# A change to a kernel

A Trainium2 kernel in raw Bass. Each change is traced through the code before it is run; then its result is given, and at the end why.

## The inputs

From the reference program:

~~~python
D_MODEL = 1024
BATCH = 1
SEQ = 256
DEPTH = 2
DEC_BATCH = 1
DEC_SEQ = 64
PAST_LEN = 128
CHUNK = 64
H_A = 4
DK_A = 128
DV_A = 128
CONV_W = 4
H_B = 4
DH_B = 64
BAND_CHUNKS = 8
REL_CLIP = 128
H_C = 4
DK_C = 64
DV_C = 64
ROPE_BASE = 10000.0
D_FF = 2816
EPS = 1e-6
NEG_INF = -1e30
MIX_A = H_A * DV_A
MIX_B = H_B * DH_B
MIX_C = H_C * DV_C
MIX = MIX_A + MIX_B + MIX_C
CONV_DIM = 2 * H_A * DK_A + H_A * DV_A
BAND = BAND_CHUNKS * CHUNK
IN_SIZES = (CONV_DIM, MIX_A, H_A, H_A, MIX_B, MIX_B, MIX_B, H_C * DK_C, H_C * DK_C, MIX_C, MIX_C)
IN_COLS = sum(IN_SIZES)
kernel_name = "hybrid_streaming_encoder_step"
_drawn_inputs = setup_inputs
def setup_inputs(seed: int = 0) -> dict:
    key = jax.random.key(seed)
    ks = jax.random.split(key, 32)
    f32 = jnp.float32
    nrm = lambda k, shape, scale: jax.random.normal(k, shape, f32) * scale
    band_len = min(BAND, PAST_LEN)
    dt = jnp.exp(jax.random.uniform(ks[20], (DEPTH, H_A), f32, math.log(1e-3), math.log(1e-1)))
    return {
        "x_prompt": nrm(ks[0], (BATCH, SEQ, D_MODEL), 1.0),
        "x_sample": nrm(ks[1], (DEC_BATCH, DEC_SEQ, D_MODEL), 1.0),
        "state_gdn": nrm(ks[2], (DEPTH, DEC_BATCH, H_A, DK_A, DV_A), DK_A ** -0.5),
        "state_conv": nrm(ks[3], (DEPTH, DEC_BATCH, CONV_W - 1, CONV_DIM), 1.0),
        "cache_band_k": nrm(ks[4], (DEPTH, DEC_BATCH, band_len, H_B, DH_B), 1.0),
        "cache_band_v": nrm(ks[5], (DEPTH, DEC_BATCH, band_len, H_B, DH_B), 1.0),
        "state_ret": nrm(ks[6], (DEPTH, DEC_BATCH, H_C, DK_C, DV_C), 0.5),
        "norm_ffn1": 1.0 + nrm(ks[7], (DEPTH, D_MODEL), 0.02),
        "w_ffn1_gate": nrm(ks[8], (DEPTH, D_MODEL, D_FF), D_MODEL ** -0.5),
        "w_ffn1_up": nrm(ks[9], (DEPTH, D_MODEL, D_FF), D_MODEL ** -0.5),
        "w_ffn1_down": nrm(ks[10], (DEPTH, D_FF, D_MODEL), D_FF ** -0.5),
        "norm_mix": 1.0 + nrm(ks[11], (DEPTH, D_MODEL), 0.02),
        "w_in": nrm(ks[12], (DEPTH, D_MODEL, IN_COLS), D_MODEL ** -0.5),
        "conv_w": nrm(ks[13], (DEPTH, CONV_W, CONV_DIM), CONV_W ** -0.5),
        "a_log": jnp.log(jax.random.uniform(ks[14], (DEPTH, H_A), f32, 1.0, 16.0)),
        "dt_bias": dt + jnp.log(-jnp.expm1(-dt)),
        "gdn_norm": 1.0 + nrm(ks[15], (DEPTH, DV_A), 0.02),
        "rel_bias": nrm(ks[16], (DEPTH, H_B, 2 * REL_CLIP + 1), 0.1),
        "w_out": nrm(ks[17], (DEPTH, MIX, D_MODEL), MIX ** -0.5),
        "norm_ffn2": 1.0 + nrm(ks[18], (DEPTH, D_MODEL), 0.02),
        "w_ffn2_gate": nrm(ks[19], (DEPTH, D_MODEL, D_FF), D_MODEL ** -0.5),
        "w_ffn2_up": nrm(ks[21], (DEPTH, D_MODEL, D_FF), D_MODEL ** -0.5),
        "w_ffn2_down": nrm(ks[22], (DEPTH, D_FF, D_MODEL), D_FF ** -0.5),
        "norm_final": 1.0 + nrm(ks[23], (D_MODEL,), 0.02),
    }
def setup_inputs(seed=0):
    import zlib
    import numpy as np
    out = dict(_drawn_inputs(seed))
    spreads = {}
    factors = {'norm_ffn1': 3.756,
     'gdn_norm': 22.617,
     'rel_bias': 23.104,
     'norm_ffn2': 5.332,
     'norm_final': 8.48,
     'cache_band_k': 3.996,
     'cache_band_v': 3.036}
    for name, (base, spread) in spreads.items():
        noise = np.random.default_rng([zlib.crc32(name.encode()), seed]).standard_normal(out[name].shape)
        drawn = base * np.exp(spread * noise) if base else spread * noise
        out[name] = jnp.asarray(drawn.astype(out[name].dtype))
    for name, factor in factors.items():
        out[name] = (out[name] * factor).astype(out[name].dtype)
    return out
~~~

## The kernel

This version passes the check below. Parts that the changes do not touch are left out, as marked.

~~~python
from contextlib import ExitStack
import math
import numpy as np
import concourse.bass as bass
from concourse import mybir
F32 = mybir.dt.float32
F32R = mybir.dt.float32r
ACT = mybir.ActivationFunctionType
ALU = mybir.AluOpType
AX_X = mybir.AxisListType.X
P = 128
DEPTH, D_MODEL, D_FF = 2, 1024, 2816
SEQ, DEC = 256, 64
T = SEQ + DEC
PAST = 128
EPS = 1e-6
NEG = -1e30
KD = D_MODEL // P
KF = D_FF // P
NJ = KF // 2
H = 4
CONV_W, CONV_DIM = 4, 1536
CB = CONV_DIM // P
IN_COLS = 3848
TAIL0 = 2048
REL = 257
PAD = CONV_W - 1
UPW = PAD + SEQ + PAD + DEC
CW = UPW - PAD
TILES = [(0, 0, 128), (128, 128, 128), (256, 256 + PAD, 64)]
LN_EXP = "natural_log_exp_and_others"
RAW, SPLIT = 4, 2
SLOT = 2048
DOWN_K = KF // 2
U_FFN = 2 * NJ + 2 * KD
U_FFN1, U_IN, U_OUT, U_FFN2 = 0, U_FFN, U_FFN + 16, U_FFN + 20
UNITS = 2 * U_FFN + 20
assert UNITS % RAW == 0
R_F1, R_MIX, R_F2, R_CONV, R_GDN, R_STATE, R_FINAL = 0, 8, 16, 24, 72, 73, 109
NPAR = 117
BUFFERS = ("vb", "kt", "aT", "Vt", "U", "Us", "Vn", "Ysb", "lm")
PAR_LOADS = 8
FIRST_CONSTS = 2 * P + 2
IN_UNITS = ([("conv", i, 256 * i) for i in range(4)] + [("tail", 0, TAIL0)]
            + [("conv", i, 256 * i) for i in (4, 5)]
            + [("kb", 0, 2312), ("qb", 0, 2056), ("vb", 0, 2568), ("z", 0, 1536), ("z", 1, 1792),
               ("qc", 0, 2824), ("kc", 0, 3080), ("vc", 0, 3336), ("gc", 0, 3592)])
CONV_UNIT = [0, 1, 2, 3, 5, 6]
LEVELS = {t: [s for s in (2, 4, 8, 16, 32, 64) if s < L] for t, (_, _, L) in enumerate(TILES)}
def weave(a, b):
    out, done = [], 0
    for i, x in enumerate(a):
        out.append(x)
        while done < len(b) and done * len(a) < (i + 1) * len(b):
            out.append(b[done])
            done += 1
    return out + b[done:]
def unit_steps(*ns):
    steps = []
    for n in ns:
        steps += [("part", n, i) for i in range(2 if IN_UNITS[n][0] == "tail" else 4)]
        if n < 15:
            steps += [("hi", n + 2), ("lo", n + 2)]
        steps += [("out", n)]
    return steps
def mix_steps():
    def levels(t):
        return [[("Y", t, s), ("Z", t, s)] for s in LEVELS[t]]
# ... lines 69 to 86 left out
    z_unit, heads = unit_steps(11), []
# ... lines 88 to 99 left out
STEPS = mix_steps()
SPLIT_ORDER = (4, 5, 0, 1, 2, 3, 6, 7)
NO_BANK = ("hi", "lo", "part", "out", "conv", "silu", "sq", "exps", "gates", "zs", "gs", "split",
           "project")
PER_TILE = ("vt", "D", "Bb", "G", "QK", "kt", "T1", "Y", "Z", "kS", "vn", "o", "Su", "on", "btok", "ctok", "cqk", "oC",
            "R")
def small_uses():
    yield ("stat", 0)
    for s in STEPS:
        if s[0] == "Z":
            yield ("Zt",) + s[1:]
            if s[2] != LEVELS[s[1]][-1]:
                yield s
        elif s[0] not in NO_BANK:
            yield s
    yield ("stat", 1)
    yield ("stat", 2)
NORMED = [s for s in STEPS if s[0] in ("on", "cv")]
LEVEL_DONE = {s[1:]: i + 1 for i, s in enumerate(s for s in STEPS if s[0] == "Z" and s[2] != LEVELS[s[1]][-1])}
assert STEPS.index(("bkc",)) < min(STEPS.index(("kS", 2)), STEPS.index(("oC", 2)))
assert STEPS.index(("oB", H - 1)) < STEPS.index(("out", 12))
SQ0, SQ_OUT = (0, 12), 8
ADD0, ADD_OUT = (0, KD), KD - 2
STORES = 10
USE = {key: (i % 4, i // 4) for i, key in enumerate(small_uses())}
def constants():
    i = np.arange(P)
    f = np.float32
    parts = {}
# ... lines 129 to 131 left out
    parts["qscale"] = np.full((P, 1), -0.5 * math.log(128.0), f)
    parts["utri"] = (i[:, None] <= i[None, :]).astype(f)
    parts["future"] = np.where(i[:, None] <= i[None, :], 0, NEG).astype(f)
    for s in (1, 2, 4, 8, 16, 32, 64):
        j, q = i[:, None], i[None, :]
        parts[f"level{s}"] = ((j // (2 * s) == q // (2 * s)) & (j // s % 2 == 0) & (q // s % 2 == 1)).astype(f)
    rot = np.zeros((P, P), f)
    for m in range(P):
        if m % 64 < 32:
# ... lines 141 to 145 left out
    half = 32
# ... lines 147 to 157 left out
    for L in (128, 64):
# ... lines 159 to 165 left out
def build(nc, x_prompt, x_sample, state_gdn, state_conv, cache_k, cache_v, state_ret, norm_ffn1, w_g1, w_u1, w_d1,
          norm_mix, w_in, conv_w, a_log, dt_bias, gdn_norm, rel_bias, w_out, norm_ffn2, w_g2, w_u2, w_d2,
          norm_final, consts, y_prompt, y_sample, p_gdn, p_conv, p_k, p_v, p_ret, s_gdn, s_conv, s_k, s_v, s_ret):
    _, CAT = constants()
    ctx = ExitStack()
    with ctx:
        def sb(name, shape, dt=F32):
            return ctx.enter_context(nc.sbuf_tensor(name, shape, dt))
        def sem(name):
            return ctx.enter_context(nc.semaphore(name))
        bias_copies = nc.dram_tensor("bias_copies", (P, H, 384), F32, kind="Internal")
# ... lines 177 to 195 left out
        with ExitStack() as ffn:
            act_hi = ffn.enter_context(nc.sbuf_tensor("act_hi", [P, KF, T], F32R))
            act_lo = ffn.enter_context(nc.sbuf_tensor("act_lo", [P, KF, T], F32R))
            gs = ffn.enter_context(nc.sbuf_tensor("gs", [P, 2, T], F32))
            prod = ffn.enter_context(nc.sbuf_tensor("prod", [P, 2, T], F32))
        with ExitStack() as ends:
            tok = ends.enter_context(nc.sbuf_tensor("tok", [P, 3, D_MODEL], F32))
            parrow = ends.enter_context(nc.sbuf_tensor("parrow", [NPAR, DEPTH, P], F32))
        with ExitStack() as shared:
            up = shared.enter_context(nc.sbuf_tensor("up", [P, 4, UPW], F32))
        with ExitStack() as shared:
            z = shared.enter_context(nc.sbuf_tensor("z", [P, 4, T], F32))
# ... lines 208 to 217 left out
        GX, AX, RX, G, BETA, ND, ED, NBE = range(8)
        rn = sb("rn", [P, 2, CW])
        edl = sb("edl", [P, 3, H])
        def square(buf, at=0, n=P):
            return buf.rearrange("p h l -> p (h l)")[:, at:at + H * n].rearrange("p (h l) -> p h l", h=H)
        B = []
        for t in range(2):
            names = "vb kt aT Vt U Us Vn" + (" Ysb lm" if t else "")
            B.append({n: sb(f"{n}{t}", [P, H, P])[:, :, :] for n in names.split()})
        B[0]["lm"], B[0]["Ysb"] = square(tmp[:, 0:4, :]), square(tmp[:, 0:4, :], H * P)
        half = H * DEC
        B.append(dict(U=square(B[1]["U"], 0, DEC), Us=square(B[1]["U"], half, DEC), Vn=square(B[1]["Us"], 0, DEC),
                      Ysb=square(B[1]["Us"], half, DEC), lm=square(B[1]["lm"], 0, DEC),
                      aT=square(B[1]["lm"], half, DEC), vb=B[1]["Vn"], kt=B[1]["Ysb"], Vt=square(rn[:, :, :], 0, DEC)))
        eD = square(tmp[:, 6:8, :])
        vn = B[0]["U"]
        osq, rno = (B[0][n].rearrange("p h l -> p (h l)") for n in ("Us", "Vn"))
# ... lines 235 to 247 left out
        psum = ctx.enter_context(nc.psum_tensor("psum", [P, 8, 512], F32))
        def C(name, rows=P, cols=None):
            at, n = CAT[name]
            return cst[0:rows, at:at + (cols or n)]
# ... lines 252 to 265 left out
        arrived = sem("arrived")
        names = ("gate_silu product act_hi_done act_lo_done x_updated sq_done squares_added rstd_done hf_done hh_done hl_done "
                 "unit_out conv_done last_kept pads_zero silu_done sq2_done rn_done qk_normed gates_in gates_act gates_done spread ed_done "
                 "eD_done lm_done tri_done level_done qs_done z_done gc_done gn_done gated maxima exps probs "
                 "rope_done upper_half qd_done oc_sq bias_masked opening act_step dve_step pool_step").split()
        S = {n: sem(n) for n in names}
        filled = [sem(f"filled{i}") for i in range(4)]
# ... lines 273 to 280 left out
        x_in = sem("x_in")
        def small(key):
            return psum[:, 4 + USE[key][0], :]
        def open_bank(pe, key):
            k, n = USE[key]
            if n:
                pe.wait_ge(drained[k], n)
        def fill(ins, key):
            ins.then_inc(filled[USE[key][0]], 1)
        def wait_filled(eng, key):
            k, n = USE[key]
            eng.wait_ge(filled[k], n + 1)
        def wait_drained(eng, key):
            k, n = USE[key]
            eng.wait_ge(drained[k], n + 1)
        class Engine:
            def __init__(self, eng, step):
                self.eng, self.step, self.counts = eng, step, {}
            def do(self, ins, name=None):
                name = name or self.step
                self.counts[name] = self.counts.get(name, 0) + 1
                ins.then_inc(S[name], 1)
                self.eng.wait_ge(S[name], self.counts[name])
            def drain(self, ins, key):
                k, n = USE[key]
                ins.then_inc(drained[k], 1)
                self.eng.wait_ge(drained[k], n + 1)
            def do_at(self, ins, s, value):
                ins.then_inc(s, 1)
                self.eng.wait_ge(s, value)
        def in_turn(eng, first, blocks, last, body):
            for n in range(first):
                body(n, 0)
            assert (blocks - first - last) % 2 == 0
            with eng.Fori(0, (blocks - first - last) // 2) as i:
                body(first, i)
                body(first + 1, i)
            for n in range(blocks - last, blocks):
                body(n, 0)
        def tap(b, j):
            return par[:, R_CONV + j * CB + b:R_CONV + j * CB + b + 1]
        block = ctx.enter_context(nc.Block())
        @block.sync
        def _(sp):
            def load(layer, u, i, src):
                sp.wait_ge(lo_done, layer * UNITS + 4 * i + u + 1)
                n = src.shape[1] * src.shape[2]
                dst = raw[:, u % RAW, 0:n].rearrange("p (k c) -> p k c", k=src.shape[1])
                sp.dma_start(dst, src).then_inc(landed[u % RAW], 16)
            def view(w, layer, row0, rows, col, cols):
                return w[bass.ds(layer, 1), row0:row0 + rows, bass.ds(col, cols)].rearrange(
                    "a (k p) c -> p (a k) c", p=P)
            def ffn_units(layer, u0, wg, wu, wd):
                def gate_up(j, i):
                    u = u0 + 2 * j
                    load(layer, u, i, view(wg, layer, 0, D_MODEL, (2 * i + j) * 256, 256))
                    load(layer, u + 1, i, view(wu, layer, 0, D_MODEL, (2 * i + j) * 256, 256))
                def down(b, i):
                    u = u0 + 2 * NJ + 2 * b
                    for r in range(2):
                        load(layer, u + r, i, view(wd, layer, r * DOWN_K * P, DOWN_K * P, (2 * i + b) * P, P))
                in_turn(sp, 1, NJ, 0, gate_up)
                in_turn(sp, 2, KD, 2, down)
# ... lines 344 to 354 left out
        def _(pool):
# ... lines 356 to 359 left out
            def idle(n):
                return pool.tensor_tensor(spare[:, n:n + 1], C("eps"), C("eps"), ALU.add)
            pool.wait_ge(first_load, 64)
            def low_parts(norm, me):
                for k in range(KD):
                    pool.wait_ge(S["hh_done"], norm * KD + k + 1)
                    me.do(pool.tensor_tensor(hl[:, k, :], tmp[:, k, 0:T], hh[:, k, :].bitcast(F32), ALU.subtract), "hl_done")
            def add_squares(f, me):
                def add(n, i):
                    if 0 < n < KD - 1:
                        pool.wait_ge(S["sq_done"], SQ0[f] + 2 * i + n + 1)
                        block = tmp[:, bass.ds(2 * i + n, 1), 0:T].rearrange("p a t -> p (a t)")
                        me.do_at(pool.tensor_tensor(tmp[:, 0, 0:T], tmp[:, 0, 0:T], block, ALU.add), S["squares_added"],
                                 ADD0[f] + 2 * i + n)
                in_turn(pool, 2, KD, 2, add)
            with pool.Fori(0, DEPTH) as layer:
# ... lines 376 to 382 left out
                for w, dst in ((a_log, ea), (dt_bias, dtb)):
                    pool.dma_start(dst[:, :], w[bass.ds(layer, 1)].to_broadcast([P, H])).then_inc(gate_loaded, 16)
                pool.dma_start(sS[:, :, :], state_gdn[bass.ds(layer, 1)].rearrange("a e h k v -> k (a e h) v")
                               ).then_inc(state_loaded, 16)
# ... lines 387 to 409 left out
                def store(dst, src):
                    nonlocal stores
                    pool.dma_start(dst, src).then_inc(stored, 16)
                    stores += 16
                one = bass.ds(layer, 1)
                for step in STEPS:
                    if step[0] == "D":
                        t = step[1]
                        L = TILES[t][2]
                        ug, bi = B[t]["Us"], B[t]["Vn"]
                        pool.wait_ge(S["gates_done"], 1)
                        if t == 2:
                            wait_drained(pool, ("Zt", 1, LEVELS[1][-1]))
                        for h in range(H):
                            me.do(pool.tensor_scalar(ug[0:L, h, 0:L], C("utri", L, L), gt[0:L, G, t, h:h + 1], None,
                                                     ALU.mult))
                            me.do(pool.tensor_scalar(bi[0:L, h, 0:L], C("ident", L, L), gt[0:L, BETA, t, h:h + 1],
                                                     None, ALU.mult), "spread" if h == H - 1 else None)
# ... lines 428 to 467 left out
            for t in range(3):
# ... lines 469 to 471 left out
                else:
                    pool.dma_start(y_sample[0], tok[0:DEC, 2, :]).then_inc(S["y_stored"], 16)
            pool.wait_ge(S["y_stored"], 48)
        @block.tensor
        def _(pe):
            def products(layer, u, i, nk, nb, hi, lo, banks, k0=0, start=True, stop=True, before=None):
                pe.wait_ge(lo_done, layer * UNITS + 4 * i + u + 1 + RAW)
                s, width = u % SPLIT, nb * P
# ... lines 480 to 490 left out
            def input_ready(norm):
                return lambda k: pe.wait_ge(S["hl_done"], norm * KD + k + 1)
            def ffn_products(layer, u0, f, norm):
                def gate_up(n, i):
                    u = u0 + 2 * n
                    if n:
                        pe.wait_ge(S["gate_silu"], NJ * f + 2 * i + n)
                    products(layer, u, i, KD, 2, hh, hl, (0, 1), before=None if n else input_ready(norm))
                    if n:
                        pe.wait_ge(S["product"], NJ * f + 2 * i + n)
                    products(layer, u + 1, i, KD, 2, hh, hl, (2, 3))
                def act_ready(k0):
                    return lambda k: pe.wait_ge(S["act_lo_done"], NJ * f + (k0 + k) // 2 + 1)
                def down(n, i):
                    u = u0 + 2 * NJ + 2 * n
                    if n == 0:
                        pe.wait_ge(S["gate_silu"], NJ * f + NJ)
                    if n >= 2:
                        pe.wait_ge(S["x_updated"], SQ0[f] + 2 * i + n - 1)
                    products(layer, u, i, DOWN_K, 1, act_hi, act_lo, (n % 2,), stop=False,
                             before=None if n else act_ready(0))
                    products(layer, u + 1, i, DOWN_K, 1, act_hi, act_lo, (n % 2,), k0=DOWN_K, start=False,
                             before=None if n else act_ready(DOWN_K))
# ... lines 514 to 520 left out
                fill(pe.matmul(small(stat)[:, 0:T], C("ones"), tmp[:, KD - 1, 0:T], start=False, stop=True), stat)
            def heads(key, L, width, lhs, rhs):
                bank = small(key)
                for h in range(H):
                    mm = pe.matmul(bank[0:L, h * width:(h + 1) * width], lhs(h), rhs(h), start=True, stop=True)
                fill(mm, key)
            def turn(out, src):
                n = src.shape[0]
                return pe.transpose(out, src, C("ident", n, n))
# ... lines 530 to 539 left out
            for n in range(DEPTH):
                turn(psum[:, 5 + n, 0:NPAR], parrow[:, n, :]).then_inc(par_turned, 1)
            with pe.Fori(0, DEPTH) as layer:
                pe.drain().then_inc(arrived, 1)
                pe.wait_ge(layer_open, layer + 1)
                ffn_products(layer, U_FFN1, 0, 0)
                for step in STEPS:
# ... lines 547 to 580 left out
                            mm.then_inc(unit_used, 1)
                    if kind in NO_BANK:
                        continue
                    if kind != "Z":
                        open_bank(pe, step)
                        bank = small(step)
                    if kind in PER_TILE:
                        c0, p0, L = TILES[t]
                        vb, kt, aT, Vt, U, Us, Vn, Ysb, lm = map(B[t].get, BUFFERS)
                        ug, bi = Us, Vn
                        q = lambda h: qkv[:, h, p0:p0 + L]
                        k = lambda h: qkv[:, H + h, p0:p0 + L]
                        state, rstate = (pS, pR) if t < 2 else (sS, sR)
# ... lines 594 to 630 left out
                    elif kind == "T1":
                        pe.wait_ge(S["tri_done"], t + 1)
                        for h in range(H):
                            mm = turn(bank[0:L, h * L:(h + 1) * L], Vt[0:L, h, 0:L])
                        fill(mm, step)
                    elif kind == "Y":
                        s = step[2]
                        if s == LEVELS[t][0]:
                            wait_drained(pe, ("T1", t))
                        else:
                            pe.wait_ge(S["level_done"], LEVEL_DONE[t, s // 2])
                            wait_drained(pe, ("Zt", t, s // 2))
                            wait_drained(pe, ("Z", t, s // 2))
                        heads(step, L, L, lambda h: Us[0:L, h, 0:L], lambda h: Vn[0:L, h, 0:L])
                    elif kind == "Z":
                        s = step[2]
                        wait_drained(pe, ("Y", t, s))
                        open_bank(pe, ("Zt", t, s))
                        heads(("Zt", t, s), L, L, lambda h: Ysb[0:L, h, 0:L], lambda h: Vt[0:L, h, 0:L])
                        if s != LEVELS[t][-1]:
                            open_bank(pe, step)
                            heads(step, L, L, lambda h: Vt[0:L, h, 0:L], lambda h: Ysb[0:L, h, 0:L])
                    elif kind == "kS":
                        heads(step, L, P, k, lambda h: state[:, h, :])
                    elif kind == "vn":
                        wait_drained(pe, ("Zt", t, LEVELS[t][-1]))
                        wait_drained(pe, ("kS", t) if t else ("vt", t))
                        heads(step, L, P, lambda h: Vt[0:L, h, 0:L], lambda h: vb[0:L, h, :])
                    elif kind == "o":
                        wait_drained(pe, ("vn", t))
                        if t:
                            pe.wait_ge(S["qs_done"], t)
                        for h in range(H):
                            if t:
# ... lines 665 to 668 left out
                    elif kind == "Su":
                        wait_drained(pe, ("kt", t))
                        heads(step, P, P, lambda h: kt[0:L, h, :], lambda h: vn[0:L, h, :])
                    elif kind == "on":
# ... lines 673 to 697 left out
                    elif kind == "pT":
                        pe.wait_ge(S["probs"], t + 1)
                        for n in range(3):
                            turn(bank[:, n * P:(n + 1) * P], prob[:, n * P:(n + 1) * P])
# ... lines 702 to 779 left out
        def _(act):
            A = act.activation
            def split_hi(layer, u, i=0, width=SLOT):
                act.wait_ge(landed[u % RAW], (layer * (UNITS // RAW) + i + u // RAW + 1) * 16)
                act.wait_ge(unit_used, layer * UNITS + 4 * i + u + 1)
                ins = A(whi[:, u % SPLIT, 0:width], raw[:, u % RAW, 0:width], ACT.Copy)
                ins.then_inc(hi_done, 1)
                act.wait_ge(hi_done, layer * UNITS + 4 * i + u + 1)
            def wait_products(layer, u, i=0):
                act.wait_ge(unit_used, layer * UNITS + 4 * i + u + 1 + SPLIT)
            def rsqrt(dst, src, scale, me, key, name, extra=0.0):
                me.drain(A(dst, src, ACT.Ln, bias=C("eps"), scale=scale), key)
                me.do(A(dst, dst, ACT.Exp, bias=extra, scale=-0.5), name)
            def ffn(layer, u0, f, norm, me):
                def gate_up(n, i):
                    u = u0 + 2 * n
                    at = bass.ds(2 * (2 * i + n), 2)
                    split_hi(layer, u + 1, i)
                    wait_products(layer, u, i)
                    if n:
                        act.wait_ge(S["product"], NJ * f + 2 * i + n)
                    me.do_at(A(gs[:, :, :], psum[:, 0:2, 0:T], ACT.Silu), S["gate_silu"], NJ * f + 2 * i + n + 1)
                    split_hi(layer, u + 2, i)
                    act.wait_ge(S["product"], NJ * f + 2 * i + n + 1)
                    me.do_at(A(act_hi[:, at, :], prod[:, :, :], ACT.Copy), S["act_hi_done"], NJ * f + 2 * i + n + 1)
                def down(n, i):
                    u = u0 + 2 * NJ + 2 * n
                    for r in range(2):
                        if u + r + 1 < UNITS:
                            split_hi(layer, u + r + 1, i, SLOT if n == KD - 1 and r else DOWN_K * P)
                    act.wait_ge(S["x_updated"], SQ0[f] + 2 * i + n + 1)
                    at = bass.ds(2 * i + n, 1)
                    me.do_at(A(tmp[:, at, 0:T], xT[:, at, :], ACT.Square), S["sq_done"], SQ0[f] + 2 * i + n + 1)
# ... lines 813 to 815 left out
            def apply_norm(norm, hf, me):
                for k in range(KD):
                    act.wait_ge(S["hf_done"], hf * KD + k + 1)
                    me.do(A(hh[:, k, :], tmp[:, k, 0:T], ACT.Copy), "hh_done")
            def statistics(i, me):
                key = ("stat", i)
                wait_filled(act, key)
                rsqrt(rstd[:, :], small(key)[:, 0:T], 1.0 / D_MODEL, me, key, "rstd_done")
# ... lines 824 to 848 left out
            with act.Fori(0, DEPTH) as layer:
# ... lines 850 to 858 left out
                for step in STEPS:
# ... lines 860 to 920 left out
                    elif kind == "D":
                        wait_filled(act, step)
                        if t:
                            if t == 2:
                                act.wait_ge(S["qs_done"], 1)
                            me.do(A(edl[:, t, :], wide(small(step))[:, :, L - 1], ACT.Exp))
                            me.do(A(eD[:, :, 0:L], wide(small(step)), ACT.Exp), "eD_done")
# ... lines 928 to 933 left out
                            me.drain(ins, step) if h == H - 1 else me.do(ins)
                    elif kind == "T1":
                        wait_filled(act, step)
                        me.drain(A(Vn[0:L, :, 0:L], wide(small(step))[0:L], ACT.Copy), step)
                    elif kind == "Y":
                        wait_filled(act, step)
                        me.drain(A(Ysb[0:L, :, 0:L], wide(small(step))[0:L], ACT.Copy), step)
                    elif kind == "vn":
                        wait_filled(act, step)
                        me.drain(A(vn[0:L, :, :].rearrange("p h v -> p (h v)"), small(step)[0:L, :], ACT.Copy), step)
# ... lines 944 to 947 left out
                    elif kind in ("on", "cv"):
                        wait_filled(act, step)
                        i = NORMED.index(step)
                        if i:
                            act.wait_ge(S["gated"], i)
                        n, scale = (H * L, 1.0 / P) if kind == "on" else (T, 1.0)
                        rsqrt(rno[:, 0:n], small(step)[:, 0:n], scale, me, step, "gn_done")
# ... lines 955 to 964 left out
                    elif kind == "sB":
                        act.wait_ge(S["maxima"], t + 1)
                        for n, (rows, a, b) in enumerate(((P, 0, P), (P, P, 3 * P), (DEC, 384, 576))):
                            me.do(A(prob[0:rows, a:b], prob[0:rows, a:b], ACT.Exp, bias=mx[0:rows, 0, n:n + 1],
# ... lines 969 to 987 left out
                    elif kind == "cm":
                        wait_drained(act, step)
                        act.wait_ge(S["qs_done"], 2)
                        me.do(A(tmp[:, 6 + t, 0:T], oC[:, t, :], ACT.Square), "oc_sq")
                    elif kind == "split":
# ... lines 993 to 995 left out
                        elif t == 2:
                            act.wait_ge(S["gated"], len(NORMED))
                        me.do(A(hh[:, k, :], tmp[:, k, 0:T], ACT.Copy), "hh_done")
                for d in range(4):
# ... lines 1000 to 1008 left out
            for t, (_, _, L) in enumerate(TILES):
                for half in range(2):
                    act.wait_ge(S["y_turned"], 2 * t + half + 1)
                    me.do(A(tok[0:L, t, half * 512:half * 512 + 512], psum[0:L, 2 * t + half, :], ACT.Copy), "y_out")
        @block.vector
        def _(dve):
            V = dve
            def split_lo(layer, u, i=0, width=SLOT):
                dve.wait_ge(hi_done, layer * UNITS + 4 * i + u + 1)
                s = u % SPLIT
                V.tensor_tensor(wlo[:, s, 0:width], raw[:, u % RAW, 0:width], whi[:, s, 0:width].bitcast(F32),
                                ALU.subtract).then_inc(lo_done, 1)
                dve.wait_ge(lo_done, layer * UNITS + 4 * i + u + 1 + RAW)
            def wait_products(layer, u, i=0):
                dve.wait_ge(unit_used, layer * UNITS + 4 * i + u + 1 + SPLIT)
            def apply_norm(col, me):
                for k in range(KD):
                    me.do(V.scalar_tensor_tensor(tmp[:, k, 0:T], xT[:, k, :], par[:, col + k:col + k + 1], rstd[:, :],
                                                 ALU.mult, ALU.mult), "hf_done")
# ... lines 1028 to 1042 left out
                def down(n, i):
                    u = u0 + 2 * NJ + 2 * n
                    for r in range(2):
                        if u + r + 1 < UNITS:
                            split_lo(layer, u + r + 1, i, SLOT if n == KD - 1 and r else DOWN_K * P)
                    wait_products(layer, u + 1, i)
                    x = xT[:, bass.ds(2 * i + n, 1), :].rearrange("p a t -> p (a t)")
                    me.do_at(V.scalar_tensor_tensor(x, psum[:, n % 2, 0:T], 0.5, x, ALU.mult, ALU.add), S["x_updated"],
                              SQ0[f] + 2 * i + n + 1)
# ... lines 1052 to 1057 left out
            with dve.Fori(0, DEPTH) as layer:
# ... lines 1059 to 1071 left out
                for step in STEPS:
                    kind, t = step[0], (step[1] if len(step) > 1 else None)
                    bank = small(step) if step in USE else None
                    if kind in PER_TILE:
                        c0, p0, L = TILES[t]
                        vb, kt, aT, Vt, U, Us, Vn, Ysb, lm = map(B[t].get, BUFFERS)
                        wide = lambda x: x[:, 0:H * L].rearrange("p (h l) -> p h l", h=H)
                        mask = lambda name: C(name, L, L)[:, None, :].to_broadcast([L, H, L])
                    if kind == "lo":
                        tail = t < len(IN_UNITS) and IN_UNITS[t][0] == "tail"
                        split_lo(layer, U_IN + t, 0, KD * P if tail else SLOT)
# ... lines 1083 to 1121 left out
                    elif kind == "D":
                        if t:
                            dve.wait_ge(S["eD_done"], t)
                        if t == 2:
                            wait_drained(dve, ("kt", 1))
                        wait_filled(dve, step)
                        for h in range(H):
# ... lines 1129 to 1131 left out
                    elif kind == "G":
                        dve.wait_ge(S["lm_done"], t + 1)
                        wait_filled(dve, step)
                        me.drain(V.tensor_tensor(U[0:L, :, 0:L], wide(bank)[0:L], lm[0:L, :, 0:L], ALU.mult), step)
# ... lines 1136 to 1138 left out
                    elif kind == "QK":
                        wait_filled(dve, step)
                        me.drain(V.tensor_tensor(aT[0:L, :, 0:L], wide(bank)[0:L], lm[0:L, :, 0:L], ALU.mult), step)
                        if t:
                            q = qkv[:, 0:H, p0:p0 + L]
                            me.do(V.tensor_tensor(q, q, eD[:, :, 0:L], ALU.mult), "qs_done")
                        me.do(V.tensor_tensor(Vt[0:L, :, 0:L], U[0:L, :, 0:L], mask("level1"), ALU.mult))
                        me.do(V.tensor_tensor(Vt[0:L, :, 0:L], mask("ident"), Vt[0:L, :, 0:L], ALU.subtract))
                        me.do(V.tensor_tensor(Us[0:L, :, 0:L], U[0:L, :, 0:L], mask("level2"), ALU.mult), "tri_done")
                    elif kind == "Z":
                        s = step[2]
                        if s != LEVELS[t][-1]:
                            wait_filled(dve, ("Y", t, s))
                            me.do(V.tensor_tensor(Us[0:L, :, 0:L], U[0:L, :, 0:L], mask(f"level{2 * s}"), ALU.mult),
                                  "level_done")
                        wait_filled(dve, ("Zt", t, s))
                        if s != LEVELS[t][-1]:
                            wait_filled(dve, step)
                        me.drain(V.tensor_tensor(Vt[0:L, :, 0:L], Vt[0:L, :, 0:L], wide(small(("Zt", t, s)))[0:L],
                                                 ALU.subtract), ("Zt", t, s))
                        if s != LEVELS[t][-1]:
                            me.drain(V.tensor_tensor(Vn[0:L, :, 0:L], Vn[0:L, :, 0:L], wide(bank)[0:L], ALU.subtract), step)
                    elif kind == "kS":
                        wait_filled(dve, step)
                        for h in range(H):
# ... lines 1164 to 1176 left out
                    elif kind == "on":
                        dve.wait_ge(S["gn_done"], NORMED.index(step) + 1)
                        dve.wait_ge(S["z_done"], 1)
                        dst = tmp[:, 0:H, c0:c0 + L]
                        me.do(V.tensor_tensor(dst, qkv[:, 0:H, p0:p0 + L], wide(rno), ALU.mult))
# ... lines 1182 to 1192 left out
                    elif kind == "sB":
# ... lines 1194 to 1199 left out
                        me.do(V.tensor_scalar(mx[:, 0, :], mx[:, 0, :], -1.0, None, ALU.mult), "maxima")
                        dve.wait_ge(S["exps"], t + 1)
                        me.do(V.reciprocal(mx[:, 2, :], mx[:, 1, :]))
                        for n, (rows, a, b) in enumerate(parts):
# ... lines 1204 to 1247 left out
                        me.do(V.tensor_tensor(dst, dst, gc[:, t, :], ALU.mult), "gated")
# ... lines 1249 to 1262 left out
_INS = ["x_prompt", "x_sample", "state_gdn", "state_conv", "cache_band_k", "cache_band_v", "state_ret", "norm_ffn1",
        "w_ffn1_gate", "w_ffn1_up", "w_ffn1_down", "norm_mix", "w_in", "conv_w", "a_log", "dt_bias", "gdn_norm",
        "rel_bias", "w_out", "norm_ffn2", "w_ffn2_gate", "w_ffn2_up", "w_ffn2_down", "norm_final"]
_OUTS = [(1, SEQ, D_MODEL), (1, DEC, D_MODEL),
# ... lines 1267 to 1270 left out
def kernel(**inputs):
# ... lines 1272 to 1278 left out
    for name, a in arrays.items():
        args.append(nc.dram_tensor(name, a.shape, mybir.dt.from_np(a.dtype), kind="ExternalInput").ap())
    for i, shape in enumerate(_OUTS):
        args.append(nc.dram_tensor(f"out_{i}", shape, F32, kind="ExternalOutput").ap())
# ... lines 1283 to 1286 left out
~~~

## The check

Each version is built for the chip and then run in the instruction-level simulator with its race detector on. The run must end, and the outputs must be finite and agree with the reference within bounds. A version can fail by a data race, a semaphore race, a deadlock, NaN or inf, wrong values, a read of memory that it has not written, or a refusal by the build. The simulator fills memory that was never written with NaN and refuses most reads of bytes that still belong to an earlier tile.

## Change 1, to the kernel above

~~~diff
--- before.py
+++ after.py
@@ -46,6 +46,7 @@
             + [("kb", 0, 2312), ("qb", 0, 2056), ("vb", 0, 2568), ("z", 0, 1536), ("z", 1, 1792),
                ("qc", 0, 2824), ("kc", 0, 3080), ("vc", 0, 3336), ("gc", 0, 3592)])
 CONV_UNIT = [0, 1, 2, 3, 5, 6]
+HB = 64
 LEVELS = {t: [s for s in (2, 4, 8, 16, 32, 64) if s < L] for t, (_, _, L) in enumerate(TILES)}
 def weave(a, b):
     out, done = [], 0
@@ -106,16 +107,11 @@
 def small_uses():
     yield ("stat", 0)
     for s in STEPS:
-        if s[0] == "Z":
-            yield ("Zt",) + s[1:]
-            if s[2] != LEVELS[s[1]][-1]:
-                yield s
-        elif s[0] not in NO_BANK:
+        if s[0] not in NO_BANK:
             yield s
     yield ("stat", 1)
     yield ("stat", 2)
 NORMED = [s for s in STEPS if s[0] in ("on", "cv")]
-LEVEL_DONE = {s[1:]: i + 1 for i, s in enumerate(s for s in STEPS if s[0] == "Z" and s[2] != LEVELS[s[1]][-1])}
 assert STEPS.index(("bkc",)) < min(STEPS.index(("kS", 2)), STEPS.index(("oC", 2)))
 assert STEPS.index(("oB", H - 1)) < STEPS.index(("out", 12))
 SQ0, SQ_OUT = (0, 12), 8
@@ -132,9 +128,11 @@
     parts["qscale"] = np.full((P, 1), -0.5 * math.log(128.0), f)
     parts["utri"] = (i[:, None] <= i[None, :]).astype(f)
     parts["future"] = np.where(i[:, None] <= i[None, :], 0, NEG).astype(f)
-    for s in (1, 2, 4, 8, 16, 32, 64):
-        j, q = i[:, None], i[None, :]
-        parts[f"level{s}"] = ((j // (2 * s) == q // (2 * s)) & (j // s % 2 == 0) & (q // s % 2 == 1)).astype(f)
+    j, q = i[:, None] % HB, i[None, 0:HB]
+    parts["block_ident"] = (j == q).astype(f)
+    parts["level1"] = ((j // 2 == q // 2) & (j % 2 == 0) & (q % 2 == 1)).astype(f)
+    for s in (2, 4, 8, 16, 32):
+        parts[f"below{s}"] = ((j // (2 * s) == q // (2 * s)) & (j // s % 2 == 1) & (q // s % 2 == 0)).astype(f)
     rot = np.zeros((P, P), f)
     for m in range(P):
         if m % 64 < 32:
@@ -226,9 +224,14 @@
             B.append({n: sb(f"{n}{t}", [P, H, P])[:, :, :] for n in names.split()})
         B[0]["lm"], B[0]["Ysb"] = square(tmp[:, 0:4, :]), square(tmp[:, 0:4, :], H * P)
         half = H * DEC
-        B.append(dict(U=square(B[1]["U"], 0, DEC), Us=square(B[1]["U"], half, DEC), Vn=square(B[1]["Us"], 0, DEC),
-                      Ysb=square(B[1]["Us"], half, DEC), lm=square(B[1]["lm"], 0, DEC),
-                      aT=square(B[1]["lm"], half, DEC), vb=B[1]["Vn"], kt=B[1]["Ysb"], Vt=square(rn[:, :, :], 0, DEC)))
+        B.append(dict(U=square(B[1]["U"], 0, DEC), Us=square(B[1]["U"], half, DEC), Vn=B[1]["Us"],
+                      Ysb=square(rn[:, :, :], 0, DEC), lm=square(B[1]["lm"], 0, DEC),
+                      aT=square(B[1]["lm"], half, DEC), vb=B[1]["Vn"], kt=B[1]["Ysb"], Vt=None))
+        def both(Vn, L):
+            v = Vn.rearrange("p h l -> p (h l)").rearrange("p (a h l) -> p a h l", a=2, h=H)
+            return v[0:L, 0], v[0:L, 1]
+        def halves(L):
+            return [slice(HB * c, HB * c + HB) for c in range(L // HB)]
         eD = square(tmp[:, 6:8, :])
         vn = B[0]["U"]
         osq, rno = (B[0][n].rearrange("p h l -> p (h l)") for n in ("Us", "Vn"))
@@ -266,7 +269,7 @@
         arrived = sem("arrived")
         names = ("gate_silu product act_hi_done act_lo_done x_updated sq_done squares_added rstd_done hf_done hh_done hl_done "
                  "unit_out conv_done last_kept pads_zero silu_done sq2_done rn_done qk_normed gates_in gates_act gates_done spread ed_done "
-                 "eD_done lm_done tri_done level_done qs_done z_done gc_done gn_done gated maxima exps probs "
+                 "eD_done lm_done tri_done assembled qs_done z_done gc_done gn_done gated maxima exps probs "
                  "rope_done upper_half qd_done oc_sq bias_masked opening act_step dve_step pool_step").split()
         S = {n: sem(n) for n in names}
         filled = [sem(f"filled{i}") for i in range(4)]
@@ -419,7 +422,12 @@
                         ug, bi = B[t]["Us"], B[t]["Vn"]
                         pool.wait_ge(S["gates_done"], 1)
                         if t == 2:
-                            wait_drained(pool, ("Zt", 1, LEVELS[1][-1]))
+                            wait_drained(pool, ("Z", 1, LEVELS[1][-1]))
+                            pool.wait_ge(S["assembled"], 2)
+                        if t == 2:
+                            bi = square(bi, 0, DEC)
+                        else:
+                            me.do(pool.memset(B[t]["Vt"][HB:P, :, 0:HB], 0.0))
                         for h in range(H):
                             me.do(pool.tensor_scalar(ug[0:L, h, 0:L], C("utri", L, L), gt[0:L, G, t, h:h + 1], None,
                                                      ALU.mult))
@@ -581,13 +589,13 @@
                             mm.then_inc(unit_used, 1)
                     if kind in NO_BANK:
                         continue
-                    if kind != "Z":
-                        open_bank(pe, step)
-                        bank = small(step)
+                    open_bank(pe, step)
+                    bank = small(step)
                     if kind in PER_TILE:
                         c0, p0, L = TILES[t]
                         vb, kt, aT, Vt, U, Us, Vn, Ysb, lm = map(B[t].get, BUFFERS)
-                        ug, bi = Us, Vn
+                        ug, bi = Us, square(Vn, 0, L)
+                        Wt, Wn = both(Vn, L)
                         q = lambda h: qkv[:, h, p0:p0 + L]
                         k = lambda h: qkv[:, H + h, p0:p0 + L]
                         state, rstate = (pS, pR) if t < 2 else (sS, sR)
@@ -631,31 +639,49 @@
                     elif kind == "T1":
                         pe.wait_ge(S["tri_done"], t + 1)
                         for h in range(H):
-                            mm = turn(bank[0:L, h * L:(h + 1) * L], Vt[0:L, h, 0:L])
+                            for r in halves(L):
+                                mm = pe.matmul(bank[r, h * HB:(h + 1) * HB], Wt[r, h, :], C("block_ident")[r, :],
+                                               start=True, stop=True)
                         fill(mm, step)
                     elif kind == "Y":
                         s = step[2]
                         if s == LEVELS[t][0]:
                             wait_drained(pe, ("T1", t))
                         else:
-                            pe.wait_ge(S["level_done"], LEVEL_DONE[t, s // 2])
-                            wait_drained(pe, ("Zt", t, s // 2))
                             wait_drained(pe, ("Z", t, s // 2))
-                        heads(step, L, L, lambda h: Us[0:L, h, 0:L], lambda h: Vn[0:L, h, 0:L])
+                        for h in range(H):
+                            cols = slice(h * HB, (h + 1) * HB)
+                            if s == HB:
+                                mm = pe.matmul(bank[HB:P, cols], U[0:HB, h, HB:P], Wn[0:HB, h, :], start=True, stop=True)
+                                continue
+                            for r in halves(L):
+                                mm = pe.matmul(bank[r, cols], U[r, h, r], Wn[r, h, :], start=True, stop=True)
+                        fill(mm, step)
                     elif kind == "Z":
                         s = step[2]
                         wait_drained(pe, ("Y", t, s))
-                        open_bank(pe, ("Zt", t, s))
-                        heads(("Zt", t, s), L, L, lambda h: Ysb[0:L, h, 0:L], lambda h: Vt[0:L, h, 0:L])
+                        for h in range(H):
+                            cols = slice(h * HB, (h + 1) * HB)
+                            if s == HB:
+                                mm = pe.matmul(bank[0:HB, cols], Ysb[HB:P, h, 0:HB], Wt[HB:P, h, :], start=True, stop=True)
+                                continue
+                            for r in halves(L):
+                                mm = pe.matmul(bank[r, cols], Ysb[r, h, 0:HB], Wt[r, h, :], start=True, stop=True)
                         if s != LEVELS[t][-1]:
-                            open_bank(pe, step)
-                            heads(step, L, L, lambda h: Vt[0:L, h, 0:L], lambda h: Ysb[0:L, h, 0:L])
+                            for h in range(H):
+                                cols = slice((H + h) * HB, (H + h + 1) * HB)
+                                for r in halves(L):
+                                    mm = pe.matmul(bank[r, cols], Wt[r, h, :], Ysb[r, h, 0:HB], start=True, stop=True)
+                        fill(mm, step)
                     elif kind == "kS":
                         heads(step, L, P, k, lambda h: state[:, h, :])
                     elif kind == "vn":
-                        wait_drained(pe, ("Zt", t, LEVELS[t][-1]))
+                        wait_drained(pe, ("Z", t, LEVELS[t][-1]))
+                        if t < 2:
+                            pe.wait_ge(S["assembled"], t + 1)
                         wait_drained(pe, ("kS", t) if t else ("vt", t))
-                        heads(step, L, P, lambda h: Vt[0:L, h, 0:L], lambda h: vb[0:L, h, :])
+                        solved = Wt if t == 2 else Vt
+                        heads(step, L, P, lambda h: solved[0:L, h, 0:L], lambda h: vb[0:L, h, :])
                     elif kind == "o":
                         wait_drained(pe, ("vn", t))
                         if t:
@@ -934,10 +960,15 @@
                             me.drain(ins, step) if h == H - 1 else me.do(ins)
                     elif kind == "T1":
                         wait_filled(act, step)
-                        me.drain(A(Vn[0:L, :, 0:L], wide(small(step))[0:L], ACT.Copy), step)
-                    elif kind == "Y":
+                        me.drain(A(both(Vn, L)[1], small(step)[0:L, 0:H * HB].rearrange("p (h l) -> p h l", h=H),
+                                   ACT.Copy), step)
+                    elif kind == "Y" and step[2] == HB:
                         wait_filled(act, step)
-                        me.drain(A(Ysb[0:L, :, 0:L], wide(small(step))[0:L], ACT.Copy), step)
+                        me.drain(A(Ysb[HB:P, :, 0:HB], small(step)[HB:P, 0:H * HB].rearrange("p (h l) -> p h l", h=H),
+                                   ACT.Copy), step)
+                        Wt, _ = both(Vn, L)
+                        for n, r in enumerate(halves(L)):
+                            me.do(A(Vt[r, :, r], Wt[r, :, :], ACT.Copy), "assembled" if n else None)
                     elif kind == "vn":
                         wait_filled(act, step)
                         me.drain(A(vn[0:L, :, :].rearrange("p h v -> p (h v)"), small(step)[0:L, :], ACT.Copy), step)
@@ -1076,7 +1107,7 @@
                         c0, p0, L = TILES[t]
                         vb, kt, aT, Vt, U, Us, Vn, Ysb, lm = map(B[t].get, BUFFERS)
                         wide = lambda x: x[:, 0:H * L].rearrange("p (h l) -> p h l", h=H)
-                        mask = lambda name: C(name, L, L)[:, None, :].to_broadcast([L, H, L])
+                        blocks = lambda name, r: C(name)[r, None, :].to_broadcast([r.stop - r.start, H, HB])
                     if kind == "lo":
                         tail = t < len(IN_UNITS) and IN_UNITS[t][0] == "tail"
                         split_lo(layer, U_IN + t, 0, KD * P if tail else SLOT)
@@ -1142,22 +1173,25 @@
                         if t:
                             q = qkv[:, 0:H, p0:p0 + L]
                             me.do(V.tensor_tensor(q, q, eD[:, :, 0:L], ALU.mult), "qs_done")
-                        me.do(V.tensor_tensor(Vt[0:L, :, 0:L], U[0:L, :, 0:L], mask("level1"), ALU.mult))
-                        me.do(V.tensor_tensor(Vt[0:L, :, 0:L], mask("ident"), Vt[0:L, :, 0:L], ALU.subtract))
-                        me.do(V.tensor_tensor(Us[0:L, :, 0:L], U[0:L, :, 0:L], mask("level2"), ALU.mult), "tri_done")
+                        Wt, _ = both(Vn, L)
+                        for r in halves(L):
+                            me.do(V.scalar_tensor_tensor(Wt[r, :, :], U[r, :, r], -1.0, blocks("level1", r), ALU.mult, ALU.mult))
+                        me.do(V.tensor_tensor(Wt, Wt, blocks("block_ident", slice(0, L)), ALU.add), "tri_done")
+                    elif kind == "Y" and step[2] != HB:
+                        wait_filled(dve, step)
+                        me.drain(V.tensor_tensor(Ysb[0:L, :, 0:HB], bank[0:L, 0:H * HB].rearrange("p (h l) -> p h l", h=H),
+                                                 blocks(f"below{step[2]}", slice(0, L)), ALU.mult), step)
                     elif kind == "Z":
                         s = step[2]
-                        if s != LEVELS[t][-1]:
-                            wait_filled(dve, ("Y", t, s))
-                            me.do(V.tensor_tensor(Us[0:L, :, 0:L], U[0:L, :, 0:L], mask(f"level{2 * s}"), ALU.mult),
-                                  "level_done")
-                        wait_filled(dve, ("Zt", t, s))
-                        if s != LEVELS[t][-1]:
-                            wait_filled(dve, step)
-                        me.drain(V.tensor_tensor(Vt[0:L, :, 0:L], Vt[0:L, :, 0:L], wide(small(("Zt", t, s)))[0:L],
-                                                 ALU.subtract), ("Zt", t, s))
-                        if s != LEVELS[t][-1]:
-                            me.drain(V.tensor_tensor(Vn[0:L, :, 0:L], Vn[0:L, :, 0:L], wide(bank)[0:L], ALU.subtract), step)
+                        wait_filled(dve, step)
+                        both_flat = Vn.rearrange("p h l -> p (h l)")
+                        if s == HB:
+                            me.drain(V.tensor_scalar(Vt[0:HB, :, HB:P], bank[0:HB, 0:H * HB].rearrange(
+                                "p (h l) -> p h l", h=H), -1.0, None, ALU.mult), step)
+                        else:
+                            n = H * HB * (1 if s == LEVELS[t][-1] else 2)
+                            me.drain(V.tensor_tensor(both_flat[0:L, 0:n], both_flat[0:L, 0:n], bank[0:L, 0:n],
+                                                     ALU.subtract), step)
                     elif kind == "kS":
                         wait_filled(dve, step)
                         for h in range(H):
~~~

### Trace

1. Hunks in order.
 - `HB = 64` is added.
 - `small_uses` yields one key per step, so the `Zt` keys and `LEVEL_DONE` go.
 - The constants `level2..64` give way to `block_ident`, a 64-wide `level1` and `below{2..32}`.
 - `B[2]` is re-aliased: `Vn` is all of `B[1]["Us"]`, `Ysb` lies in `rn`, `Vt` is None. `both` and `halves` are new.
 - Semaphore `level_done` becomes `assembled`.
 - Pool "D" has new waits and a memset of `Vt`.
 - PE: T1, Y, Z and vn work on 64-blocks.
 - ACT: T1 writes `Wn`; Y is evacuated there only at s=64, followed by two assembly copies.
 - DVE: QK, Y and Z are rewritten.

2. Arithmetic, first level. QK writes `Wt = -U*level1`, then adds `block_ident`, so Wt is I−U1 per 64-block. T1 is `matmul(lhsT=Wt[r], rhs=block_ident[r])`, which is Wtᵀ = Wn. Y is UᵀWn = (Wt U)ᵀ over the whole block, and masking comes afterwards. Is late masking the same? Entry (a,b) kept by `below{s}` has a in the odd s-block and b in the even one. Wt is block-diagonal at size s, so the sum over j stays in b's even block, where U[j,a] is exactly the old masked part. The results are equal.

3. Later levels. Z puts Ysbᵀ Wt = Wt Us Wt in columns 0:256 and Wtᵀ Ysb in 256:512. DVE subtracts flat 0:512 from `both_flat`, whose first 256 columns are Wt and next 256 Wn by `"p (a h l) -> p a h l"`, a=2. The columns match. For t=2 the levels are 2..32. At s=32 only 256 columns are produced and `n` is 256.

4. Level 64, t<2. Y(64): `U[0:64,h,64:128]`ᵀ·Wn0 goes to `bank[64:128]`, and ACT copies that to `Ysb[64:128]`. Z(64): lhsT `Ysb[64:128,h,0:64]`, rhs `Wt[64:128]`, output `bank[0:64]` = W0 U01 W1. DVE writes its negative to `Vt[0:64,:,64:128]`. The diagonal blocks come from ACT, and the lower-left block from `pool.memset(B[t]["Vt"][HB:P, :, 0:HB], 0.0)`. All four quarters of Vt have a writer before vn.

5. Does vn wait for each? `wait_drained(pe, ("Z", t, 64))` covers DVE and `assembled >= t+1` covers ACT: the t=0 loop increments once at n=1, giving 1, and t=1 gives 2. The memset precedes the `spread` increment on Pool, with `me.do` waiting after it. PE's wait on `spread` is in lines left out, but its products read `ug` and `bi`, which that increment announces. For t=2, `solved = Wt`, and no printed line indexes the None.

6. Bank counts. Each Y, Z and T1 step is opened once, filled once (on its last matmul, after both column halves) and drained once. At Y, ACT and DVE split on `step[2] == HB`, so exactly one of them drains. `drained[k]` waits n before reopening, so increments by different engines cannot overtake each other. Z at 512 fp32 columns is exactly one bank.

7. Matmul legality. Halves use K partitions 64:128 and output partitions 64:128; Y(64) goes rows 0 to outputs 64, Z(64) rows 64 to outputs 0. The Trainium skill lets operands start at 0/32/64/96, with the tile position following them. Do two row tiles collide in one bank? In T1, and in Y/Z at s<64, rows 0:64 write quadrants 0-1 and rows 64:128 write quadrants 2-3; at s=64 each of Y and Z uses one row tile. The skill measures the collision per bank × quadrant, and its vendor quote is stricter; here no quadrant is shared across row tiles within a step. Each product has start and stop, so clearing the written bits loses no sum.

8. New early write: DVE writes Wt into `Vn` at QK, where `bi` lay. Can PE still be reading `bi`? `bi` holds the spread beta, which Pool writes in D before `spread`; its PE use is in unprinted lines. DVE waits `lm_done` at G and then QK's fill. Matmuls complete in program order, so any use before QK has ended. A use placed after QK would have met T1's old overwrite of the same bytes as well, though QK is slightly earlier.

9. Ysb reuse. DVE overwrites Ysb at Y(2s) after waiting for Y(2s)'s fill, which follows Z(s) on PE and Z(s)'s drain. ACT's write at s=64 waits for Y(64)'s fill, and PE issued that after `wait_drained(Z,t,32)`, so the DVE write of Ysb at s=32 and PE's read of it are both ordered before. For t=2, `rn` is 2·323 = 646 columns, which holds 256; the same columns were Vt(2) from QK(2) on, so the window only shrinks.

10. ACT's assembly reads Wt, whose last DVE write is Z(32); the same chain orders it. ACT's diagonal writes and DVE's Z(64) write may run together on rows 0:64 of Vt, at columns 0:64 and 64:128 of each head. These are interleaved but disjoint bytes. The memset is elsewhere, on rows 64:128, columns 0:64.

11. Tile 2 aliases. `Vn(2)` is all of Us1, which after this change holds only `ug(1)`, read by PE at D(1). `ug(2)` overwrites the upper half of U1, last read by PE at Y(1,64); Pool waits for Z(1,64) drained, which is later. `vb(2)` is Vn1, and Z(1,64) and the assembly now read Vn1 where formerly Y(1,64) was the last reader. Could vt(2) fall between them? Its place is in `mix_steps`, partly left out. If it follows Z(1,64) in STEPS, its fill follows those matmuls; the evacuating engine is not printed, and the assembly copies precede it in program order if that is ACT. Y and Z are listed as a pair in `levels`, which makes a place between them unlikely. This is the one residue.

12. Waits and cycles. Each engine walks STEPS in order, and the new waits point to the same or earlier steps: DVE Y needs PE Y, PE Z needs DVE Y. Pool at D(2) needs Z(1,64) and `assembled` 2, and the old code waited on the matching `Zt` use. No cycle appears. `assembled` replaces a name in the same list `S` is built from; the per-layer clear is left out.

13. Operand rules. DVE pairs start in the same quadrant: `U[r,:,r]` with `C("level1")[r]`, and Wt with `block_ident` at 0. Each PSUM operation has one PSUM input. Pool's memset is SBUF. `mask` and the `Zt` keys have no remaining printed use. The constants shrink from seven 128-wide masks to seven 64-wide ones.

14. Weighing: the riskiest new access is PE's Z(1,64) read of `Wt[HB:P]` in Vn1 beside the reuse as `vb(2)`; for U1 and Us1 the line `wait_drained(pool, ("Z", 1, LEVELS[1][-1]))` closes the alias, and for PE's read of Vn1 the in-order fill does if vt(2) follows. Nothing printed fails, so a pass is expected; if not, a data race on that alias comes first.

Verdict before the run: it passes the check (chance of passing: 82 in 100).

### Result

The version passed the check. It also gave the right result on a Trainium2 chip.

## Why change 1 passed

A near version failed with a data race:

~~~text
PsumBankConflict: PSUM bank conflict (core 0): DVE READ(psum) and the earlier PE WRITE(psum) both use PSUM bank 4, partitions 0-31, and nothing orders them: the earlier instruction is PE instruction #2257 and engine DVE is only synchronized with PE instructions through #2236.
Prior Instruction I-2526 :  PE Matmult out=[dt.float32@psum_set+2304:[[4096, 64], [1, 64]]] in=[dt.float32@tmp_set+512:[[2584, 64], [1, 64]], dt.float32@Vn0_set:[[512, 64], [1, 64]]] start_tensor_calc=True stop_tensor_calc=True tile_size=(64, 64) tile_position=(0, 0) 
[cut]
~~~

From that version to this one:

~~~diff
--- before.py
+++ after.py
@@ -590,7 +590,6 @@
                     if kind in NO_BANK:
                         continue
-                    if kind != "Z":
-                        open_bank(pe, step)
-                        bank = small(step)
+                    open_bank(pe, step)
+                    bank = small(step)
                     if kind in PER_TILE:
                         c0, p0, L = TILES[t]
~~~

The result could most easily have broken at the PE's Z step. Formerly Z took its two banks itself, with `open_bank(pe, ("Zt", t, s))` and `open_bank(pe, step)`. Now one key serves both halves, and its products write `bank[r, cols]`. So `bank` must be Z's own bank and that bank must be free. The unconditional `open_bank(pe, step)` and `bank = small(step)` ensure both: PE waits on `drained[k]` until the earlier uses of that bank are drained.

The near version kept `if kind != "Z":`. In it, Z waited for no bank and `bank` still named the bank of an earlier step, while `fill(mm, step)` signalled Z's own key. The message fits: the PE matmul goes to `psum_set+2304`, which is 4*512+256, bank 4 column 256. Its inputs are `tmp_set+512` (tile 0's `Ysb`) and `Vn0_set`, with 64 rows at `tile_position=(0, 0)`. That is Z's second product for head 0. DVE was synchronized with PE only through #2236, the matmul is #2257. Which DVE read it was is not printed; likely it is an evacuation from bank 4.

The rule, from the message and from the Trainium skill's PSUM page: two engines on one bank and quadrant need an order.

The trace in hindsight. The forecast was right. Step 6 decided it: "Each Y, Z and T1 step is opened once" holds because of the unconditional `open_bank(pe, step)`, though the step does not quote that line or consider `bank` going stale. Step 13's seven masks, step 9's 646 columns and step 5's counts recompute correctly. One phrase of step 1 is false: `vn` does not work on 64-blocks, since its product still reads `solved[0:L, h, 0:L]`, 128 wide for tiles 0 and 1. Steps 4 and 5 treat it as the whole `Vt`, so nothing rested on that phrase.

Steps 8 and 11 rested on left-out lines: PE's use of `bi`, and the place and evacuation of `vt` for tile 2. The simulator's pass reports no race there in this build. Step 7's row tiles are supported on the chip by the right result of its run.

To carry over. When two bank keys of a step are merged into one, check that the generic bank opening and the `bank` variable now cover that step, since a guard kept from the old scheme leaves it writing an earlier step's bank unopened.
